# A change to a kernel

A Trainium2 kernel in raw Bass. Each change is traced through the code before it is run; then its result is given, and at the end why.

## The inputs

From the reference program:

~~~python
D_MODEL = 1024
BATCH = 1
SEQ = 512
DEPTH = 1
DEC_BATCH = 8
DEC_SEQ = 1
PAST_LEN = 2048
PAGE_SIZE = 128
MLA_HEADS = 16
Q_LORA = 384
KV_LORA = 256
NOPE_DIM = 64
ROPE_DIM = 32
V_DIM = 64
ROPE_THETA = 10000.0
Q_BLOCK = 128
SM_SCALE = 1.0 / math.sqrt(NOPE_DIM + ROPE_DIM)
SSM_EXPAND = 2
D_INNER = SSM_EXPAND * D_MODEL
SSM_HEAD_DIM = 64
SSM_HEADS = D_INNER // SSM_HEAD_DIM
SSM_GROUPS = 8
HEADS_PER_GROUP = SSM_HEADS // SSM_GROUPS
D_STATE = 128
CONV_W = 4
CONV_DIM = D_INNER + 2 * SSM_GROUPS * D_STATE
SSD_CHUNK = 128
D_FF = 4 * D_MODEL
EPS = 1e-6
IN_SPLITS = (Q_LORA, KV_LORA, ROPE_DIM, D_INNER, CONV_DIM, SSM_HEADS, D_MODEL, D_MODEL)
D_IN_PROJ = sum(IN_SPLITS)
kernel_name = "hybrid_mla_ssd_gated_decode_step"
~~~

The reference program's inputs, by name, type and shape:

~~~text
x_prompt: float32 [1, 512, 1024]
x_sample: float32 [8, 1, 1024]
cache_kv_latent: float32 [1, 160, 128, 256]
cache_k_rope: float32 [1, 160, 128, 32]
state_ssm: float32 [1, 8, 32, 64, 128]
state_conv: float32 [1, 8, 3, 4096]
page_table: int32 [8, 16]
w_in: float32 [1, 1024, 8896]
g_pre_mix: float32 [1, 1024]
g_q: float32 [1, 384]
w_uq: float32 [1, 384, 16, 96]
g_kv: float32 [1, 256]
w_uk: float32 [1, 256, 16, 64]
w_uv: float32 [1, 256, 16, 64]
w_conv: float32 [1, 4, 4096]
b_conv: float32 [1, 4096]
dt_bias: float32 [1, 32]
a_log: float32 [1, 32]
d_skip: float32 [1, 32]
g_ssm: float32 [1, 2048]
w_br_attn: float32 [1, 1024, 1024]
w_br_ssm: float32 [1, 2048, 1024]
w_out: float32 [1, 1024, 1024]
g_post_mix: float32 [1, 1024]
g_pre_mlp: float32 [1, 1024]
w_up: float32 [1, 1024, 4096]
w_down: float32 [1, 4096, 1024]
g_post_mlp: float32 [1, 1024]
~~~

## The kernel

This version passes the check below. Parts that the changes do not touch are left out, as marked.

~~~python
import numpy as np
import concourse.bass as bass
from concourse import mybir
from contextlib import ExitStack
F32 = mybir.dt.float32
F32R = mybir.dt.float32r
I32 = mybir.dt.int32
ALU = mybir.AluOpType
ACT = mybir.ActivationFunctionType
AX = mybir.AxisListType
P = 128
D_MODEL, SEQ, NB = 1024, 512, 8
T = SEQ + NB
HALF = T // 2
PAST, PAGE = 2048, 128
HEADS, Q_LORA, KV_LORA, NOPE, ROPE, V_DIM = 16, 384, 256, 64, 32, 64
D_INNER, SSM_HEADS, GROUPS, STATE, CONV_W = 2048, 32, 8, 128, 4
HPG = SSM_HEADS // GROUPS
CONV_DIM = D_INNER + 2 * GROUPS * STATE
D_FF = 4096
EPS = 1e-6
SM_SCALE = 1.0 / float(np.sqrt(NOPE + ROPE))
NEG = -1e30
CHUNK = 128
NCH = SEQ // CHUNK
KT = D_MODEL // P
TOKT = 65
N_PHYS = 160
PAGES = PAST // PAGE
KPAGE = KV_LORA + ROPE
RAWW = 3 + SEQ + 4 * NB
CONVW = RAWW - 3
# ... lines 33 to 46 stand in the diff
LIN_D = LIN_C + len(FIRST_LIN) + 7 * len(STEADY_LIN) + len(LAST_LIN)
LIN_OV = LIN_D + NB * len(ROW_LIN)
LIN_E = LIN_OV + 1
LIN_F = LIN_E + KT
LIN_N = LIN_F + KT
# ... lines 52 to 60 left out
class Place:
    def __init__(self, index, slot, turn):
        self.index, self.slot, self.turn = index, slot, turn
    def next(self):
        return Place(self.index + 1, 1 - self.slot, self.turn + self.slot)
def fixed(n):
    return Place(n, n % 2, n // 2)
# ... lines 68 to 76 left out
def c_lin(i, name):
    return c_place(LIN_C, FIRST_LIN, STEADY_LIN, LAST_LIN, i, name)
def c_chunk(i, name):
    return c_place(CH_C, FIRST_CH, STEADY_CH, LAST_CH, i, name)
# ... lines 81 to 83 left out
    def link(self, ins):
        self.local += 1
        ins.then_inc(self.sem, 1)
        self.eng.wait_ge(self.sem, self.i * self.per + (self.base + self.local))
# ... lines 88 to 91 left out
        assert self.local == self.per, f"links per iteration: {self.local}, stated {self.per}"
        self.base += trips * self.per
        self.local, self.i, self.per = 0, 0, 0
SMALL = {}
# ... lines 96 to 102 stand in the diff
    pt_done pt_ready pv_done o_ready a_row a_seg a_ecs a_exp y_done state_ready state_out
    yg_ready sqg_ready g_stat g_diag g_val g_hi g_ready z_tanh groups_over
    oa_hi oa_ready pg_k0 pg_k1 pg_r qb_ready sc_done s_bias s_exp  ga_tanh gb_tanh
    bias_row top_row m_row m_col s_own s_mix p_tr p_row o_lat o_row o_sum o_done olat_hi_s olat_ready ov_hi ov_ready mg_val mg_hi mg_ready
    x_sum mix_sum x2_sum acc_sum mix_sq x_again n_stat n_diag x2_val x2_sq h_val h_hi h_ready relu_a f_hi f_ready acc_sq y_val y_out""".split()
def _lay_small():
    at = 0
    for name, n in (("gpre", 8), ("gq", 3), ("gkv", 2), ("gssm", 16), ("gpost", 8), ("gpremlp", 8),
                    ("gpostmlp", 8), ("dskip", 16), ("dtbias", 1), ("alog", 1), ("conv", 8 * 4 * 5)):
# ... lines 112 to 115 left out
def build_layer(nc, d, o):
    ctx = ExitStack()
    with ctx:
# ... lines 119 to 122 left out
        w_stage = sb("w_stage", [P, 2, 1024])
# ... lines 124 to 127 left out
        mid_hi = sb("mid_hi", [P, KT, T], F32R)
        mid_lo = sb("mid_lo", [P, KT, T], F32R)
# ... lines 130 to 136 left out
        ident = sb("ident", [P, P])
# ... lines 138 to 141 left out
        ones = sb("ones", [P, P])
        rows = sb("rows", [P, 2, NCH, SSM_HEADS])
        cs3 = sb("cs3", [SSM_HEADS, SEQ + 16])
# ... lines 145 to 150 left out
        ckv_s = sb("ckv_s", [P, 2, NB])
# ... lines 152 to 155 left out
        diag_flat = sb("diag", [P, T])
# ... lines 157 to 160 left out
        ahead = sb("ahead", [SSM_HEADS, 1])
# ... lines 162 to 169 left out
        sq = part(KT * T, "p (k t) -> p k t", k=KT)
        lat = part(5 * T, "p (k t) -> p k t", k=5)
        dtw = part(5 * T, "p (k t) -> p k t", k=5)
        at[0] = 0
        raw = part(4 * RAWW, "p (k t) -> p k t", k=4)
        Kt = part(2 * T, "p (h t) -> p h t", h=2)
# ... lines 176 to 181 left out
        state = part(256)
# ... lines 183 to 192 left out
        V = part(512, "p (c v) -> p c v", c=NCH)
        Pq = part(1024, "p (u s) -> p u s", u=2)
        PT = part(512)
        sS = part(2048, "p (t b n) -> p t b n", t=2, b=NB)
# ... lines 197 to 221 left out
        lin = ctx.enter_context(nc.psum_tensor("lin", [P, 2, 2, 512], F32))
        Pb = ctx.enter_context(nc.psum_tensor("Pb", [P, 4, 512], F32))
        def small_of(name, k=0):
            a, _ = SMALL[name]
            return small[:, bass.ds(k + a, 1)] if not isinstance(k, int) else small[:, a + k:a + k + 1]
# ... lines 227 to 234 left out
        def spread(ap2, n):
            p_, a_ = ap2.shape
            return ap2.rearrange("p (a o) -> p a o", o=1).to_broadcast([p_, a_, n])
        def repeat(ap2, n):
            p_, a_ = ap2.shape
            return ap2.rearrange("p (o a) -> p o a", o=1).to_broadcast([p_, n, a_])
        S = {n: sem(n) for n in SEMAPHORES}
        block = ctx.enter_context(nc.Block())
        @block.sync
        def _(sp):
# ... lines 245 to 260 left out
            for dst, name in ((small, "small"), (ident, "ident"), (ropet, "ropet"), (amask, "amask"),
                              (smask, "smask")):
                sp.dma_start(dst[:, :], d[name]).then_inc(S["consts_in"], 16)
# ... lines 264 to 281 left out
            sp.wait_ge(S["xc_ready"], 4 * GROUPS)
            sp.wait_ge(S["conv_out"], 16 * GROUPS)
# ... lines 284 to 287 left out
            for n in ("st_out0", "st_out1", "state_out"):
                sp.wait_ge(S[n], 16 * GROUPS)
            sp.wait_ge(S["kpe_out"], 16)
# ... lines 291 to 314 left out
        def _(pool):
            def split(first, last):
                for i in range(0, (last - first) // 2):
                    for j in range(2):
                        slot = (first + j) % 2
                        pool.wait_ge(S["w_hi_done"], i * 2 + (first + j + 1))
# ... lines 321 to 336 left out
        def _(pe):
# ... lines 338 to 343 left out
            def linear(pl, ch, offs, rhs, opens=True, between=None, rhs_ready=None, at_turn=None):
# ... lines 345 to 348 left out
                def passes(k, of):
                    off, (rh, rl) = offs[k], rhs[k]
                    for w, r, p in of:
                        r = (rh, rl)[r]
                        for hf in range(2):
                            mm = pe.matmul(lin[:, pl.slot, hf, 0:HALF], w[:, ch.slot, off:off + P],
# ... lines 355 to 369 left out
                for k in range(n):
                    mm = passes(k, ((w_lo, 0, 2),))
                mm.then_inc(S["lin_done"], 1)
# ... lines 373 to 376 left out
            def statistics(out, src, n):
                for c in range(8):
                    for k in range(n):
                        mm = pe.matmul(out[:, c:c + 1], src[:, k, TOKT * c:TOKT * (c + 1)], ones[:, 0:1],
                                       start=(k == 0), stop=(k == n - 1))
                return mm
            def broadcast_stat(pl):
                free_slot(pl)
                for hf in range(2):
                    mm = pe.matmul(lin[:, pl.slot, hf, 0:HALF], ones[0:TOKT, :], diag[0:TOKT, 4 * hf:4 * hf + 4, :],
                                   start=True, stop=True)
                mm.then_inc(S["lin_done"], 1)
            K8 = [k * P for k in range(KT)]
            pe.wait_ge(S["ones_set"], 1)
            pe.wait_ge(S["consts_in"], 16 * 5)
            pe.wait_ge(S["x_sum"], 1)
            statistics(Pb[0:TOKT, 2, 0:8], sq, 2).then_inc(S["stat_done"], 1)
            pe.wait_ge(S["rstd_diag"], 1)
# ... lines 395 to 415 stand in the diff
                g = i - 1
                def project(name, between=None):
                    if has_in:
                        linear(c_lin(i, name), c_chunk(i, name), K8, act_rhs(), between=between)
                def queries(h):
                    linear(c_lin(i, f"uq{h}"), c_chunk(i, "UQ"), [k * 256 + h * P for k in range(3)],
                           mid_rhs(0, 3), opens=(h == 0))
                def keys():
                    linear(c_lin(i, "uk"), c_chunk(i, "UKV"), [0, P], mid_rhs(3, 2))
                def value_rows():
                    ch, pl = c_chunk(i, "UKV"), c_lin(i, "uv")
                    free_slot(pl)
                    for c in range(NCH):
                        for k in range(2):
# ... lines 430 to 433 left out
                            for n, (x, w) in enumerate(((a, wh), (a, wl), (b, wh))):
                                mm = pe.matmul(lin[:, pl.slot, 0, c * P:(c + 1) * P], x, w,
                                               start=(k == 0 and n == 0), stop=(k == 1 and n == 2))
                    mm.then_inc(S["lin_done"], 1)
                def latent_queries():
                    ch, pl = c_chunk(i, "UKV"), c_lin(i, "ql")
                    free_slot(pl)
                    pe.wait_ge(S["lin_free"], c_lin(i, "uq1").index + 1)
                    for k in range(2):
                        out = lin[:, pl.slot, 0, 16 * k:16 * k + 16]
                        for n, (w, r) in enumerate(((w_hi, qbd_hi), (w_hi, qbd_lo), (w_lo, qbd_hi))):
                            mm = pe.matmul(out, w[:, ch.slot, 256 + k * P:384 + k * P], r[:, :],
# ... lines 446 to 461 stand in the diff
                    keys()
                    value_rows()
                    latent_queries()
                    return
                def scores(u):
# ... lines 467 to 469 left out
                    pe.matmul(Pb[:, pb, 0:(q + 1) * P], Qt[:, h, q * P:(q + 1) * P], Kt[:, h, 0:(q + 1) * P],
                              start=True, stop=False)
                    pe.matmul(Pb[:, pb, q * P:(q + 1) * P], ident[:, :], amask[:, :],
                              start=False, stop=True).then_inc(S["scores"], 1)
                def transposes(u):
                    q, pb = u % 4, u % 2
                    pe.wait_ge(S["prob_ready"], g * 8 + (u + 1))
                    for j in range(q + 1):
                        tr = pe.transpose(Pb[:, 2, j * P:(j + 1) * P], Pq[:, pb, j * P:(j + 1) * P], ident[:, :])
                    tr.then_inc(S["pt_done"], 1)
                def values(u):
                    h, q, pb = u // 4, u % 4, u % 2
                    pe.wait_ge(S["pt_ready"], g * 8 + (u + 1))
                    for j in range(q + 1):
                        mm = pe.matmul(Pb[64 * h:64 * h + 64, pb, 0:P], V[:, j, 64 * h:64 * h + 64],
                                       PT[:, j * P:(j + 1) * P], start=(j == 0), stop=(j == q))
                    mm.then_inc(S["pv_done"], 1)
# ... lines 487 to 498 left out
                def scan_back(c):
                    pe.wait_ge(S["lin_free"], c_lin(i, f"sA{c}").index + 1)
# ... lines 501 to 509 left out
                if g == 0:
                    pe.wait_ge(S["rows_ready"], 1)
                    pe.wait_ge(S["sdec_ready"], 1)
                pe.wait_ge(S["xc_ready"], g * 4 + 4)
                def on_all(name, k):
                    pl = c_lin(i, name)
                    free_slot(pl)
                    for b in range(NB):
                        mm = pe.matmul(lin[:, pl.slot, b // 4, (b % 4) * P:(b % 4 + 1) * P],
                                       xc[:, k, SAMP0 + 4 * b:SAMP0 + 4 * b + 1].to_broadcast([P, P]), ident[:, :],
                                       start=True, stop=True)
                    mm.then_inc(S["lin_done"], 1)
                on_all("bB", 2)
                pe.wait_ge(S["q_ready"], g * 2 + 2)
                pe.wait_ge(S["lin_free"], c_lin(i - 1, "uv").index + 1)
# ... lines 525 to 542 left out
                def group_statistics():
                    pe.wait_ge(S["o_ready"], g * 8 + 8)
                    pe.wait_ge(S["sqg_ready"], g * 2 + 2)
                    statistics(Pb[0:TOKT, 2, 0:8], sqg, 2).then_inc(S["g_stat"], 1)
# ... lines 547 to 569 left out
            def row_scores(b):
# ... lines 571 to 585 left out
                for q in range(4):
                    rows_q = slice(32 * q, 32 * q + 32)
                    for n in range(4):
                        mm = pe.matmul(Pb[32 * n:32 * n + 32, bank, :].rearrange("p (i t) -> p i t", i=4)[:, :, rows_q],
                                       qpb[:, q, :], kT[bank][:, 4 * n:4 * n + 4, 256:KPAGE],
                                       start=False, stop=(q == 3))
                mm.then_inc(S["sc_done"], 1)
# ... lines 593 to 596 left out
            def row_spread(b):
# ... lines 598 to 601 left out
                for i in range(4):
                    tr = pe.transpose(Pb[:, 2, i * P:(i + 1) * P], Pexp[:, i * P:(i + 1) * P], ident[:, :])
                tr.then_inc(S["p_tr"], 1)
            def row_values(b):
# ... lines 606 to 609 left out
                for i in range(4):
                    for n in range(4):
                        mm = pe.matmul(Pb[32 * n:32 * n + 32, 3, 0:256], PTs[:, i, 32 * n:32 * n + 32],
                                       kr[:, 4 * n + i, :], start=(i == 0), stop=(i == 3))
                mm.then_inc(S["o_lat"], 1)
            def row_merge(b):
# ... lines 616 to 621 left out
                for k in range(2):
                    mm = pe.matmul(Pb[:, 3, 256 + 16 * k:272 + 16 * k], ol_sb[:, k * P:(k + 1) * P], mix_w,
                                   start=True, stop=True)
                mm.then_inc(S["o_sum"], 1)
# ... lines 626 to 636 left out
            for pr in range(8):
# ... lines 638 to 640 left out
                for k in range(2):
# ... lines 642 to 644 left out
                    for n, (w, r) in enumerate(((w_hi, view[0]), (w_hi, view[1]), (w_lo, view[0]))):
                        mm = pe.matmul(lin[:, pl.slot, 0, 16 * pr:16 * pr + 16], w[:, ch.slot, off:off + P], r,
# ... lines 647 to 649 left out
            mm.then_inc(S["lin_done"], 1)
# ... lines 651 to 660 left out
            statistics(Pb[0:TOKT, 0, 0:8], sqsum, 1).then_inc(S["n_stat"], 1)
# ... lines 662 to 664 left out
            statistics(Pb[0:TOKT, 0, 8:16], sqsum, 1).then_inc(S["n_stat"], 1)
# ... lines 666 to 686 left out
            statistics(Pb[0:TOKT, 0, 0:8], sqsum, 1).then_inc(S["n_stat"], 1)
# ... lines 688 to 690 left out
        def _(act):
# ... lines 692 to 694 left out
            def round_chunk(ch):
                act.wait_ge(S[f"w_loaded{ch.slot}"], ch.turn * 16 + 16)
                if not (isinstance(ch.index, int) and ch.index < 2):
                    act.wait_ge(S["w_used"], ch.index - 1)
                act.activation(w_hi[:, ch.slot, :], w_stage[:, ch.slot, :], ACT.Copy).then_inc(S["w_hi_done"], 1)
            for k in range(4):
                act.wait_ge(S[f"x_in{k}"], 16)
                act.activation(sq[:, 2 * k:2 * k + 2, :], x_sb[:, 2 * k:2 * k + 2, :], ACT.Square
                               ).then_inc(S["sq_x"], 1)
            act.wait_ge(S["consts_in"], 16 * 5)
            act.activation(ahead[:, :], small_of("alog")[0:32, :], ACT.Exp).then_inc(S["exp_alog"], 1)
            round_chunk(fixed(0))
# ... lines 707 to 712 stand in the diff
                           bias=small_of("dtbias")[0:32, :]).then_inc(S["dt_raw"], 1)
            for k in range(5):
                round_chunk(fixed(2 + k))
                done(fixed(2 + k))
                act.activation(cols(sq[:, k, :]), lin_cols(fixed(2 + k)), ACT.Square).then_inc(S["lat_sq"], 1)
                if k == 0:
                    act.wait_ge(S["dt_raw"], 1)
# ... lines 720 to 748 stand in the diff
                    if between:
                        between()
                    if has_in:
                        pl = c_lin(i, IN_LIN[k])
                        done(pl)
                        act.activation(raw[:, k, 3:3 + HALF], lin[:, pl.slot, 0, 0:HALF], ACT.Copy)
                        act.activation(raw[:, k, 3 + HALF:3 + SEQ], lin[:, pl.slot, 1, 0:SEQ - HALF], ACT.Copy
                                       ).then_inc(S["raw_act"], 1)
                def z_evac(k):
# ... lines 758 to 773 stand in the diff
                    pl = c_lin(i, f"uq{h}")
                    done(pl)
                    act.activation(cols(Qt[0:64, h, :]), lin_cols(pl, 0, 64), ACT.Copy)
                    act.activation(qbd_hi[64 * h:64 * h + 64, 8 * h:8 * h + 8],
                                   lin[0:64, pl.slot, 1, HALF - NB:HALF], ACT.Copy).then_inc(S["qbd_hi_s"], 1)
                def keys_out():
                    pl = c_lin(i, "uk")
                    done(pl)
                    act.activation(cols(Kt[0:64, 0, :]), lin_cols(pl, 0, 64), ACT.Copy).then_inc(S["k_act"], 1)
                    pl = c_lin(i, "uv")
                    done(pl)
# ... lines 785 to 806 stand in the diff
                    act.wait_ge(S["max_bias"], g * 8 + (u + 1))
                    act.activation(Pq[:, pb, 0:(q + 1) * P], Pb[:, pb, 0:(q + 1) * P], ACT.Exp,
                                   bias=sm[:, 2 + pb:3 + pb], scale=SM_SCALE, accum_out=sm[:, 4 + pb:5 + pb]
                                   ).then_inc(S["exp_done"], 1)
                if has_in:
                    history()
                raw_evac(0)
                exponent(0)
                def weights_out(u):
                    q = u % 4
                    act.wait_ge(S["pt_done"], g * 8 + (u + 1))
                    act.activation(PT[:, 0:(q + 1) * P], Pb[:, 2, 0:(q + 1) * P], ACT.Copy).then_inc(S["pt_ready"], 1)
                def output_out(u):
                    h, q, pb = u // 4, u % 4, u % 2
                    act.wait_ge(S["pv_done"], g * 8 + (u + 1))
                    act.activation(at_g(o_attn[64 * h:64 * h + 64], g)[:, q * P:(q + 1) * P],
                                   Pb[64 * h:64 * h + 64, pb, 0:P], ACT.Copy).then_inc(S["o_ready"], 1)
                for c in range(NCH):
# ... lines 825 to 829 left out
                    act.activation(Brow[:, :], lin[:, pl.slot, 1, 256:384], ACT.Copy).then_inc(S["a_row"], 1)
                    exponent(u + 1)
                    act.wait_ge(S["a_seg"], g * 4 + (c + 1))
                    act.activation(ecs[:, :, :], lin[:, pl.slot, 0, :].rearrange("p (h l) -> p h l", h=HPG),
                                   ACT.Exp).then_inc(S["a_ecs"], 1)
# ... lines 835 to 851 left out
                    if c == 0:
                        for t in range(2):
                            act.wait_ge(S["st_new"], g * 2 + (t + 1))
                            act.dma_start(o["stateT"][:, g * 4 + 2 * t:g * 4 + 2 * t + 2, :, :].rearrange(
                                "b h p n -> (h p) b n"), sS[:, t]).then_inc(S[f"st_out{t}"], 16)
# ... lines 857 to 865 left out
                act.dma_start(o["ssmT"][g], state[:, :]).then_inc(S["state_out"], 16)
# ... lines 867 to 872 left out
                for t in range(2):
                    act.wait_ge(S["g_val"], g * 2 + (t + 1))
                    act.activation(mid_hi[:, 5 + t, :], yT[:, t, :], ACT.Copy).then_inc(S["g_hi"], 1)
# ... lines 876 to 896 left out
            for k in range(KT):
                act.wait_ge(S["lin_done"], LIN_D)
                act.activation(mid_hi[:, k, 0:SEQ], o_attn[:, k, :], ACT.Copy).then_inc(S["oa_hi"], 1)
            act.wait_ge(S["groups_over"], 3)
            for n in ("st_out0", "st_out1", "state_out", "conv_out"):
                act.wait_ge(S[n], 16 * GROUPS)
            act.wait_ge(S["kpe_out"], 16)
# ... lines 904 to 906 left out
            def row(b, last):
# ... lines 908 to 914 left out
                act.activation(sms[:, 4:5], lin[:, pl_of("SN").slot, 1, P:P + 1], ACT.Exp, bias=sms[:, 2:3],
                               scale=-SM_SCALE).then_inc(S["s_mix"], 1)
                act.wait_ge(S["bias_row"], b + 1)
                act.activation(srow[0:1, 192:224], srow[0:1, 160:192], ACT.Exp, scale=SM_SCALE).then_inc(S["s_own"], 1)
# ... lines 919 to 925 left out
                if not last:
                    act.wait_ge(S["o_lat"], b + 1)
                    act.sem_inc(S["act_gate"], 1)
                    load_rows(b + 1, 8, PAGES)
                done(pl_of("gb"))
                act.activation(cols(tg[:, :]), lin_cols(pl_of("gb")), ACT.Tanh, scale=0.5).then_inc(S["gb_tanh"], 1)
# ... lines 932 to 940 left out
            for h in range(2):
                src = lin[64 * h:64 * h + 64, LIN_OV % 2, 0, 0:128].rearrange("p (k b h) -> p k b h", k=8, h=2)
                act.activation(mid_hi[64 * h:64 * h + 64, :, SEQ:T], src[:, :, :, h], ACT.Copy).then_inc(S["ov_hi"], 1)
            for i in range(0, KT // 2):
                for j in range(2):
                    round_chunk(looped(CH_E, 2, i, j + 1))
                    act.wait_ge(S["mg_val"], i * 2 + (j + 1))
                    act.activation(at_g(act_hi, i * 2 + j), etmp[:, j, :], ACT.Copy).then_inc(S["mg_hi"], 1)
# ... lines 949 to 957 left out
            for k in range(KT):
                act.wait_ge(S["h_val"], k + 1)
                act.activation(act_hi[:, k, :], mix[:, k, :], ACT.Copy).then_inc(S["h_hi"], 1)
# ... lines 961 to 987 left out
        def _(dve):
# ... lines 989 to 992 left out
            def inverse_rms(src, mean_scale, signal):
                ms, y, t = st[0:TOKT, 0, :], st[0:TOKT, 1, :], st[0:TOKT, 2, :]
                link(dve.tensor_scalar(ms, src, mean_scale, EPS, ALU.mult, ALU.add))
                link(dve.tensor_single_scalar(y.bitcast(I32), ms.bitcast(I32), 1, ALU.logical_shift_right))
                link(dve.tensor_scalar(y.bitcast(I32), y.bitcast(I32), -1.0, float(0x5f3759df), ALU.mult, ALU.add))
                for _ in range(3):
                    link(dve.tensor_tensor(t, y, y, ALU.mult))
                    link(dve.scalar_tensor_tensor(t, t, -0.5, ms, ALU.mult, ALU.mult))
                    link(dve.scalar_tensor_tensor(y, t, 1.5, y, ALU.add, ALU.mult))
                dve.tensor_tensor(diag[0:TOKT], repeat(ident[0:TOKT, 0:TOKT], 8), spread(y, TOKT), ALU.mult
                                  ).then_inc(signal, 1)
            def normed(n, src, gain, pl, val, hi_of, lo_of, s_val, s_hi, s_ready, base):
                done(pl)
                def low(k):
                    dve.wait_ge(s_hi, base + k + 1)
                    dve.tensor_tensor(lo_of(k), val(k), hi_of(k).bitcast(F32), ALU.subtract).then_inc(s_ready, 1)
                for k in range(n):
                    dve.scalar_tensor_tensor(cols(val(k)), cols(src(k)), gain(k), lin_cols(pl), ALU.mult, ALU.mult
                                             ).then_inc(s_val, 1)
                    if k:
                        low(k - 1)
                low(n - 1)
                dve.nop().then_inc(S["lin_free"], 1)
            dve.memset(ones[:, :], 1.0).then_inc(S["ones_set"], 1)
# ... lines 1017 to 1021 left out
            dve.wait_ge(S["consts_in"], 16 * 5)
# ... lines 1023 to 1025 left out
            dve.wait_ge(S["exp_alog"], 1)
            link(dve.tensor_scalar(ahead[:, :], ahead[:, :], -1.0, None, ALU.mult))
            for k in range(1, 4):
                dve.wait_ge(S["sq_x"], k + 1)
# ... lines 1030 to 1033 left out
            dve.wait_ge(S["stat_done"], 1)
# ... lines 1035 to 1038 left out
            def softplus():
                dve.wait_ge(S["sp_ln"], 1)
                x_, e_, u_, l_, m_ = [dtw[0:32, k, :] for k in range(5)]
                link(dve.tensor_scalar(u_, e_, 1.0, -1.0, ALU.add, ALU.add))
                link(dve.tensor_scalar(m_, u_, 0.0, None, ALU.is_equal))
                link(dve.tensor_tensor(u_, u_, m_, ALU.add))
                link(dve.tensor_tensor(l_, l_, m_, ALU.add))
                link(dve.reciprocal(u_, u_))
                link(dve.tensor_tensor(l_, l_, u_, ALU.mult))
                link(dve.tensor_tensor(l_, l_, e_, ALU.mult))
                link(dve.scalar_tensor_tensor(x_, x_, 0.0, l_, ALU.max, ALU.add))
                link(dve.tensor_scalar(u_[:, 0:SEQ], x_[:, 0:SEQ], ahead[:, :], None, ALU.mult))
                dve.memset(m_[:, 0:CHUNK], 1.0)
                link(dve.tensor_copy(cs3[:, SEQ:SEQ + NB], x_[:, SEQ:T]))
                for c in range(NCH):
                    last = dve.tensor_tensor_scan(cs3[:, CHUNK * c:CHUNK * (c + 1)], m_[:, 0:CHUNK],
                                                  u_[:, CHUNK * c:CHUNK * (c + 1)], 0.0, ALU.mult, ALU.add)
                last.then_inc(S["cs_ready"], 1)
            done(fixed(1))
            link(dve.tensor_tensor(cols(x_sb[64:96, 7, :]), lin_cols(fixed(1), 96, 128), cols(ropet[96:128, :]), ALU.mult))
            link(dve.tensor_tensor(cols(Kt[64:96, 0, :]), lin_cols(fixed(1), 64, 96), cols(ropet[64:96, :]), ALU.mult))
            link(dve.tensor_tensor(Kt[64:96, 0, :], Kt[64:96, 0, :], x_sb[64:96, 7, :], ALU.add))
            dve.tensor_copy(Kt[64:96, 1, :], Kt[64:96, 0, :])
            for h in range(2):
                dve.tensor_copy(Kt[96:128, h, :], Kt[64:96, 0, :])
            dve.wait_ge(S["dt_raw"], 1)
            dve.tensor_copy(kpe_s[64:96, :], Kt[64:96, 0, SEQ:T]).then_inc(S["lin_free"], 1)
            for k in range(5):
# ... lines 1067 to 1093 stand in the diff
                g = i - 1
                def raw_samples(k):
                    if has_in:
                        pl = c_lin(i, IN_LIN[k])
                        done(pl)
                        if k == 0:
                            dve.wait_ge(S["hist_in"], i * 16 + 16)
                        dve.wait_ge(S["raw_act"], i * 4 + (k + 1))
                        dve.tensor_copy(raw[:, k, SAMP0 + 3:RAWW:4], lin[:, pl.slot, 1, HALF - NB:HALF]
                                        ).then_inc(S["lin_free"], 1)
                def z_gate(k):
                    dve.wait_ge(S["z_tanh"], i * 2 + (k + 1))
# ... lines 1106 to 1112 stand in the diff
                    dve.wait_ge(S["lin_free"], c_lin(i, IN_LIN[k]).index + 1)
                    if has_rest:
                        dve.wait_ge(S["xc_ready"], i * 4)
                    link(dve.tensor_scalar(a, raw[:, k, 0:CONVW], tap(0), tap(4), ALU.mult, ALU.add))
                    link(dve.scalar_tensor_tensor(a, raw[:, k, 1:1 + CONVW], tap(1), a, ALU.mult, ALU.add))
# ... lines 1118 to 1125 stand in the diff
                    pl = c_lin(i, f"uq{h}")
                    done(pl)
                    link(dve.tensor_tensor(cols(Qt[64:128, h, :]), lin_cols(pl, 64, 128), cols(ropet[64:128, :]), ALU.mult))
                    dve.wait_ge(S["qbd_hi_s"], i * 2 + (h + 1))
                    dve.tensor_tensor(qbd_lo[64 * h:64 * h + 64, 8 * h:8 * h + 8],
                                      lin[0:64, pl.slot, 1, HALF - NB:HALF],
                                      qbd_hi[64 * h:64 * h + 64, 8 * h:8 * h + 8].bitcast(F32), ALU.subtract
                                      ).then_inc(S["lin_free"], 1)
                    link(dve.tensor_copy(rtmp[64:96, 0:NB], Qt[96:128, h, SEQ:T]))
                    dve.tensor_tensor(qpe_s[64:96, :, i * 2 + h], Qt[64:96, h, SEQ:T], rtmp[64:96, 0:NB], ALU.add
                                      ).then_inc(S["q_ready"], 1)
                def scaled_state(t):
                    dve.wait_ge(S[f"st_in{t}"], i * 16 + 16)
                    dve.tensor_tensor(sS[:, t], sS[:, t], spread(sdec_all[:, i, t, 8:16], STATE), ALU.mult)
                def keys_out():
                    pl = c_lin(i, "uk")
                    done(pl)
                    dve.wait_ge(S["k_act"], i + 1)
                    dve.tensor_copy(cols(Kt[0:64, 1, :]), lin_cols(pl, 64, 128)).then_inc(S["lin_free"], 1)
                    pl = c_lin(i, "uv")
# ... lines 1146 to 1149 left out
                def latents_out():
                    pl = c_lin(i, "ql")
                    done(pl)
                    for k in range(2):
                        cp = dve.tensor_copy(qlat[:, k, :, bass.ds(i * 2, 2)],
# ... lines 1155 to 1179 stand in the diff
                    q, pb = u % 4, u % 2
                    dve.wait_ge(S["scores"], g * 8 + (u + 1))
                    link(dve.reduce_max(sm[:, pb:pb + 1], Pb[:, pb, 0:(q + 1) * P], AX.X))
                    dve.tensor_scalar(sm[:, 2 + pb:3 + pb], sm[:, pb:pb + 1], -SM_SCALE, None, ALU.mult
# ... lines 1184 to 1190 left out
                def scan_front(c):
                    pl = c_lin(i, f"sA{c}")
# ... lines 1193 to 1195 left out
                    dve.tensor_tensor(seg[:, :, :], lin[:, pl.slot, 0, :].rearrange("p (h l) -> p h l", h=HPG),
                                      repeat(smask[:, :], HPG), ALU.min).then_inc(S["a_seg"], 1)
# ... lines 1198 to 1209 left out
                def scan_back(c):
# ... lines 1211 to 1215 left out
                    if c == 0:
                        dve.tensor_copy(state[:, :], Pb[:, 3, 256:512]).then_inc(S["state_ready"], 1)
# ... lines 1218 to 1229 left out
                dve.wait_ge(S["xc_ready"], g * 4 + 4)
# ... lines 1231 to 1234 left out
                for t in range(2):
                    link(dve.tensor_tensor(sT[:, :, :], bB, spread(dtx[:, t, :], STATE), ALU.mult))
                    dve.tensor_tensor(sS[:, t], sS[:, t], sT[:, :, :], ALU.add).then_inc(S["st_new"], 1)
# ... lines 1238 to 1241 left out
                def sample_y(t):
                    pl = c_lin(i, "bC")
                    if t == 0:
                        dve.wait_ge(S["xc_ready"], i * 4)
# ... lines 1246 to 1469 left out
def weight_stream(w_in, w_uq, w_uk, w_uv, w_br_attn, w_br_ssm, w_out, w_up, w_down):
# ... lines 1471 to 1496 left out
    def group_rest(name, g):
# ... lines 1498 to 1501 left out
        elif name == "UKV":
            uk = w_uk[:, 2 * g:2 * g + 2, :].reshape(KV_LORA, P)
            uv = w_uv[:, 2 * g:2 * g + 2, :].reshape(KV_LORA, P)
# ... lines 1505 to 1536 left out
def lay_out(x):
# ... lines 1538 to 1543 left out
    conv = np.concatenate([a["w_conv"][0], a["b_conv"][0][None]], axis=0).T
# ... lines 1545 to 1579 left out
    hist = np.zeros((GROUPS, P, 4, NB, 4), np.float32)
# ... lines 1581 to 1584 left out
def give_back(r, chan):
# ... lines 1586 to 1588 left out
    conv = np.zeros((CONV_DIM, RAWW - SEQ), np.float32)
    conv[chan.reshape(-1)] = r["convT"].transpose(0, 2, 1, 3).reshape(-1, RAWW - SEQ)
    rows = conv[:, 3:].reshape(CONV_DIM, NB, 4)[:, :, 1:4]
# ... lines 1592 to 1609 left out
~~~

## The check

Each version is built for the chip and then run in the instruction-level simulator with its race detector on. The run must end, and the outputs must be finite and agree with the reference within bounds. A version can fail by a data race, a semaphore race, a deadlock, NaN or inf, wrong values, a read of memory that it has not written, or a refusal by the build. The simulator fills memory that was never written with NaN and refuses most reads of bytes that still belong to an earlier tile.

## Change 1, to the kernel above

~~~diff
--- before.py
+++ after.py
@@ -33,14 +33,15 @@
 SAMP0 = SEQ + 3
 IN_LIN = ["x0", "x1", "b", "c", "z0", "z1"]
 S_LIN = [f"s{m}" for m in range(8)]
-FIRST_LIN = IN_LIN + ["uq0", "uq1", "uk", "uv", "ql"]
+FIRST_LIN = ["x0", "x1", "bcq", "b", "c", "bckv", "z0", "z1", "uq0", "uq1", "uk", "uv", "ql"]
+FIRST_CONV = [3, 0, 1, 2]
 STEADY_LIN = (["bB", "x0", "sA0", "x1", "bC", "sA1", "b", "sA2", "c", "sA3", "z0", "z1", "uq0", "bc", "uq1", "uk", "uv", "ql"]
               + S_LIN)
 LAST_LIN = ["bB", "sA0", "bC", "sA1", "sA2", "sA3", "bc"] + S_LIN
 FIRST_CH = IN_LIN + ["UQ", "UKV"]
 STEADY_CH = IN_LIN + ["UQ", "UKV", "SA", "SB"]
 LAST_CH = ["SA", "SB"]
-PRE_LIN = ["bcx", "misc", "q0", "q1", "q2", "kv0", "kv1", "bcq", "bckv"]
+PRE_LIN = ["bcx", "misc", "q0", "q1", "q2", "kv0", "kv1"]
 PRE_CH = ["misc", "q0", "q1", "q2", "kv0", "kv1"]
 ROW_LIN = ["SN", "ga", "gb"]
 LIN_C = len(PRE_LIN)
@@ -96,7 +97,7 @@
 ARENA = 18836
 DMA_SCRATCH = 1024
 SEMAPHORES = """w_loaded0 w_loaded1 w_split w_used w_hi_done dve_chain act_chain lin_done lin_free
-    x_in0 x_in1 x_in2 x_in3 consts_in ones_set pe_gate sp_gate act_gate exp_alog sq_x stat_done rstd_diag norm_val norm_hi act_ready
+    sdec_rhs x_in0 x_in1 x_in2 x_in3 consts_in ones_set pe_gate sp_gate act_gate exp_alog sq_x stat_done rstd_diag norm_val norm_hi act_ready
     dt_raw kpe_ready lat_sq sp_ln cs_ready rows_tr rows_ready kv_val kv_out kpe_out arena_free
     hist_in conv_out raw_act conv_acc conv_tanh xc_ready qbd_hi_s q_ready k_act v_act
     sdec_mm sdec_ready st_in0 st_in1 st_new st_out0 st_out1 scores max_bias exp_done prob_ready
@@ -395,21 +396,19 @@
             broadcast_stat(fixed(0))
             for k in range(6):
                 linear(fixed(1 + k), fixed(k), K8, act_rhs(), rhs_ready=(S["act_ready"], 0) if k == 0 else None)
-            pe.wait_ge(S["cs_ready"], 1)
-            for c in range(NCH):
-                pe.transpose(Pb[:, 3, 32 * c:32 * c + 32], cs3[:, CHUNK * c:CHUNK * (c + 1)], ident[0:32, 0:32])
-            for c in range(NCH):
-                tr = pe.transpose(Pb[:, 3, 128 + 32 * c:160 + 32 * c], dtw[0:32, 0, CHUNK * c:CHUNK * (c + 1)],
-                                  ident[0:32, 0:32])
-            tr.then_inc(S["rows_tr"], 1)
-            pe.wait_ge(S["lat_sq"], 3)
-            statistics(Pb[0:TOKT, 2, 8:16], sq[:, 0:3, :], 3).then_inc(S["stat_done"], 1)
-            pe.wait_ge(S["lat_sq"], 5)
-            statistics(Pb[0:TOKT, 0, 0:8], sq[:, 3:5, :], 2).then_inc(S["stat_done"], 1)
-            pe.wait_ge(S["rstd_diag"], 2)
-            broadcast_stat(fixed(7))
-            pe.wait_ge(S["rstd_diag"], 3)
-            broadcast_stat(fixed(8))
+            def scan_rows():
+                pe.wait_ge(S["cs_ready"], 1)
+                for c in range(NCH):
+                    pe.transpose(Pb[:, 3, 32 * c:32 * c + 32], cs3[:, CHUNK * c:CHUNK * (c + 1)], ident[0:32, 0:32])
+                for c in range(NCH):
+                    tr = pe.transpose(Pb[:, 3, 128 + 32 * c:160 + 32 * c], dtw[0:32, 0, CHUNK * c:CHUNK * (c + 1)],
+                                      ident[0:32, 0:32])
+                tr.then_inc(S["rows_tr"], 1)
+            def latent_statistics():
+                pe.wait_ge(S["lat_sq"], 3)
+                statistics(Pb[0:TOKT, 2, 8:16], sq[:, 0:3, :], 3).then_inc(S["stat_done"], 1)
+                pe.wait_ge(S["lat_sq"], 5)
+                statistics(Pb[0:TOKT, 0, 0:8], sq[:, 3:5, :], 2).then_inc(S["stat_done"], 1)
             def group(i):
                 has_in = not (isinstance(i, int) and i == GROUPS)
                 has_rest = not (isinstance(i, int) and i == 0)
@@ -446,16 +445,21 @@
                                            start=(n == 0), stop=(n == 2))
                     mm.then_inc(S["lin_done"], 1)
                 if not has_rest:
-                    for name in IN_LIN:
-                        project(name)
-                    pe.wait_ge(S["cs_ready"], 1)
-                    pe.wait_ge(S["sp_ln"], 2)
-                    for f in range(GROUPS):
-                        for h in range(HPG):
-                            mm = pe.matmul(Pb[:, 1, 64 * f + 16 * h:64 * f + 16 * h + 16],
-                                           ident[0:32, 4 * f + h:4 * f + h + 1].to_broadcast([32, P]),
-                                           cs3[:, SEQ:SEQ + 16], start=True, stop=True)
-                    mm.then_inc(S["sdec_mm"], 1)
+                    project("x0")
+                    latent_statistics()
+                    project("x1")
+                    scan_rows()
+                    pe.wait_ge(S["rstd_diag"], 2)
+                    broadcast_stat(c_lin(0, "bcq"))
+                    project("b")
+                    project("c")
+                    pe.wait_ge(S["rstd_diag"], 3)
+                    broadcast_stat(c_lin(0, "bckv"))
+                    project("z0")
+                    project("z1")
+                    pe.wait_ge(S["sdec_rhs"], 1)
+                    pe.matmul(Pb[:, 1, :], ones[0:32, :], diag_flat[0:32, 0:SSM_HEADS * 16], start=True, stop=True
+                              ).then_inc(S["sdec_mm"], 1)
                     pe.wait_ge(S["act_ready"], KT + 5)
                     queries(0)
                     queries(1)
@@ -707,6 +711,10 @@
             for k in range(KT):
                 act.wait_ge(S["norm_val"], k + 1)
                 act.activation(act_hi[:, k, :], sq[:, k, :], ACT.Copy).then_inc(S["norm_hi"], 1)
+            act.dma_start(raw[:, :, SAMP0:RAWW], d["hist"][0]).then_inc(S["hist_in"], 16)
+            for t in range(2):
+                act.dma_start(sS[:, t], d["state"][:, 2 * t:2 * t + 2, :, :].rearrange("b h p n -> (h p) b n")
+                              ).then_inc(S[f"st_in{t}"], 16)
             round_chunk(fixed(1))
             done(fixed(1))
             act.activation(cols(dtw[0:32, 0, :]), lin_cols(fixed(1), 0, 32), ACT.Identity,
@@ -720,29 +728,20 @@
                     chain.link(act.activation(dtw[0:32, 1, :], dtw[0:32, 0, :], ACT.Abs))
                     chain.link(act.activation(dtw[0:32, 1, :], dtw[0:32, 1, :], ACT.Exp, scale=-1.0))
                     act.activation(dtw[0:32, 3, :], dtw[0:32, 1, :], ACT.Ln, bias=1.0).then_inc(S["sp_ln"], 1)
-            for k in range(5):
-                act.wait_ge(S["norm_val"], KT + k + 1)
-                act.activation(mid_hi[:, k, :], sq[:, k, :], ACT.Copy).then_inc(S["norm_hi"], 1)
-            act.dma_start(o["kvT"], sq[:, 3:5, :]).then_inc(S["kv_out"], 16)
-            act.dma_start(o["kpeT"], Kt[64:96, 0, :]).then_inc(S["kpe_out"], 16)
-            act.wait_ge(S["cs_ready"], 1)
-            act.activation(cs3[:, SEQ + 8:SEQ + 16], dtw[0:32, 0, SEQ:T], ACT.Exp, scale=ahead[:, :]
-                           ).then_inc(S["sp_ln"], 1)
-            act.wait_ge(S["kv_out"], 16)
-            act.wait_ge(S["rows_ready"], 1)
+            def latents_rounded(first, last):
+                for k in range(first, last):
+                    act.wait_ge(S["norm_val"], KT + k + 1)
+                    act.activation(mid_hi[:, k, :], sq[:, k, :], ACT.Copy).then_inc(S["norm_hi"], 1)
             def group(i):
                 has_in = not (isinstance(i, int) and i == GROUPS)
                 has_rest = not (isinstance(i, int) and i == 0)
                 g = i - 1
                 hist = d["hist"]
                 def history():
-                    if has_rest:
-                        act.wait_ge(S["xc_ready"], i * 4)
-                        act.wait_ge(S["conv_out"], i * 16)
-                        act.dma_start(raw[:, :, SAMP0:RAWW],
-                                      hist[bass.ds(i, 1)].rearrange("a p k c -> p (a k) c")).then_inc(S["hist_in"], 16)
-                    else:
-                        act.dma_start(raw[:, :, SAMP0:RAWW], hist[0]).then_inc(S["hist_in"], 16)
+                    act.wait_ge(S["xc_ready"], i * 4)
+                    act.wait_ge(S["conv_out"], i * 16)
+                    act.dma_start(raw[:, :, SAMP0:RAWW],
+                                  hist[bass.ds(i, 1)].rearrange("a p k c -> p (a k) c")).then_inc(S["hist_in"], 16)
                 def raw_evac(k, between=None):
                     if has_in:
                         round_chunk(c_chunk(i, IN_LIN[k]).next())
@@ -758,16 +757,16 @@
                     pl = c_lin(i, f"z{k}")
                     done(pl)
                     act.activation(cols(sz_of(i, k)), lin_cols(pl), ACT.Tanh, scale=0.5).then_inc(S["z_tanh"], 1)
-                def conv_tanh(k):
-                    act.wait_ge(S["conv_acc"], i * 4 + (k + 1))
+                def conv_tanh(n):
+                    k = n if has_rest else FIRST_CONV[n]
+                    act.wait_ge(S["conv_acc"], i * 4 + (n + 1))
                     act.activation(xc[:, k, :], cacc[:, k, :], ACT.Tanh).then_inc(S["conv_tanh"], 1)
                 def conv_rows_out():
                     act.wait_ge(S["lin_free"], c_lin(i, "c").index + 1)
                     act.dma_start(o["convT"][i], raw[:, :, SEQ:RAWW]).then_inc(S["conv_out"], 16)
                 def state_in():
                     for t in range(2):
-                        if has_rest:
-                            act.wait_ge(S[f"st_out{t}"], i * 16)
+                        act.wait_ge(S[f"st_out{t}"], i * 16)
                         act.dma_start(sS[:, t], d["state"][:, i * 4 + 2 * t:i * 4 + 2 * t + 2, :, :].rearrange(
                             "b h p n -> (h p) b n")).then_inc(S[f"st_in{t}"], 16)
                 def queries_out(h):
@@ -785,22 +784,33 @@
                     act.activation(V[:, 0:2, :], lin[:, pl.slot, 0, 0:256].rearrange("p (c v) -> p c v", c=2), ACT.Copy
                                    ).then_inc(S["v_act"], 1)
                 if not has_rest:
-                    history()
-                    for k in range(4):
-                        raw_evac(k)
-                        if k:
-                            conv_tanh(k - 1)
-                    for k in range(2):
-                        round_chunk(c_chunk(i, f"z{k}").next())
-                        z_evac(k)
-                    conv_tanh(3)
+                    raw_evac(0)
+                    act.wait_ge(S["cs_ready"], 1)
+                    act.activation(cs3[:, SEQ + 8:SEQ + 16], dtw[0:32, 0, SEQ:T], ACT.Exp, scale=ahead[:, :]
+                                   ).then_inc(S["sp_ln"], 1)
+                    raw_evac(1)
+                    latents_rounded(0, 3)
+                    raw_evac(2)
+                    raw_evac(3)
+                    latents_rounded(3, 5)
+                    act.dma_start(o["kvT"], sq[:, 3:5, :]).then_inc(S["kv_out"], 16)
+                    act.dma_start(o["kpeT"], Kt[64:96, 0, :]).then_inc(S["kpe_out"], 16)
+                    round_chunk(c_chunk(i, "z0").next())
+                    z_evac(0)
+                    act.wait_ge(S["kv_out"], 16)
+                    conv_tanh(0)
+                    round_chunk(c_chunk(i, "z1").next())
+                    z_evac(1)
+                    conv_tanh(1)
                     conv_rows_out()
-                    state_in()
+                    conv_tanh(2)
                     round_chunk(c_chunk(i, "UKV"))
                     queries_out(0)
                     queries_out(1)
+                    conv_tanh(3)
                     round_chunk(c_chunk(i, "UKV").next())
                     keys_out()
+                    act.wait_ge(S["rows_ready"], 1)
                     return
                 def exponent(u):
                     q, pb = u % 4, u % 2
@@ -1067,27 +1077,25 @@
                 done(fixed(2 + k))
                 dve.wait_ge(S["lat_sq"], k + 1)
                 dve.tensor_copy(cols(lat[:, k, :]), lin_cols(fixed(2 + k))).then_inc(S["lin_free"], 1)
-                if k == 1:
-                    softplus()
-            dve.wait_ge(S["stat_done"], 2)
-            inverse_rms(Pb[0:TOKT, 2, 8:16], 1.0 / Q_LORA, S["rstd_diag"])
-            normed(3, lambda k: lat[:, k, :], lambda k: small_of("gq", k), fixed(7), lambda k: sq[:, k, :],
-                   lambda k: mid_hi[:, k, :], lambda k: mid_lo[:, k, :],
-                   S["norm_val"], S["norm_hi"], S["act_ready"], KT)
-            dve.wait_ge(S["stat_done"], 3)
-            inverse_rms(Pb[0:TOKT, 0, 0:8], 1.0 / KV_LORA, S["rstd_diag"])
-            normed(2, lambda k: lat[:, 3 + k, :], lambda k: small_of("gkv", k), fixed(8), lambda k: sq[:, 3 + k, :],
-                   lambda k: mid_hi[:, 3 + k, :], lambda k: mid_lo[:, 3 + k, :],
-                   S["norm_val"], S["norm_hi"], S["act_ready"], KT + 3)
-            dve.tensor_copy(ckv_s[:, :, :], sq[:, 3:5, SEQ:T])
-            dve.wait_ge(S["rows_tr"], 1)
-            dve.tensor_scalar(rows[:, 0, :, :].rearrange("p c h -> p (c h)"), Pb[:, 3, 0:128], -1.0, None, ALU.mult)
-            dve.tensor_copy(rows[:, 1, :, :].rearrange("p c h -> p (c h)"), Pb[:, 3, 128:256]
-                            ).then_inc(S["rows_ready"], 1)
-            dve.wait_ge(S["sp_ln"], 2)
-            dve.wait_ge(S["rows_ready"], 1)
-            dve.wait_ge(S["norm_hi"], KT + 5)
-            link(dve.memset(raw[:, :, 0:3], 0.0))
+            softplus()
+            def query_latents():
+                normed(3, lambda k: lat[:, k, :], lambda k: small_of("gq", k), c_lin(0, "bcq"), lambda k: sq[:, k, :],
+                       lambda k: mid_hi[:, k, :], lambda k: mid_lo[:, k, :],
+                       S["norm_val"], S["norm_hi"], S["act_ready"], KT)
+            def key_latents():
+                normed(2, lambda k: lat[:, 3 + k, :], lambda k: small_of("gkv", k), c_lin(0, "bckv"),
+                       lambda k: sq[:, 3 + k, :], lambda k: mid_hi[:, 3 + k, :], lambda k: mid_lo[:, 3 + k, :],
+                       S["norm_val"], S["norm_hi"], S["act_ready"], KT + 3)
+                dve.tensor_copy(ckv_s[:, :, :], sq[:, 3:5, SEQ:T])
+            def scan_rows():
+                dve.wait_ge(S["rows_tr"], 1)
+                dve.tensor_scalar(rows[:, 0, :, :].rearrange("p c h -> p (c h)"), Pb[:, 3, 0:128], -1.0, None, ALU.mult)
+                dve.tensor_copy(rows[:, 1, :, :].rearrange("p c h -> p (c h)"), Pb[:, 3, 128:256]
+                                ).then_inc(S["rows_ready"], 1)
+                dve.wait_ge(S["sp_ln"], 2)
+                dve.tensor_tensor(diag_flat[0:32, 0:SSM_HEADS * 16].rearrange("p (h c) -> p h c", c=16),
+                                  spread(ident[0:32, 0:32], 16), repeat(cs3[:, SEQ:SEQ + 16], SSM_HEADS), ALU.mult
+                                  ).then_inc(S["sdec_rhs"], 1)
             def group(i):
                 has_in = not (isinstance(i, int) and i == GROUPS)
                 has_rest = not (isinstance(i, int) and i == 0)
@@ -1106,7 +1114,8 @@
                     pl = c_lin(i, f"z{k}")
                     dve.scalar_tensor_tensor(cols(sz_of(i, k)), cols(sz_of(i, k)), 1.0, lin_cols(pl),
                                              ALU.add, ALU.mult).then_inc(S["lin_free"], 1)
-                def conv(k):
+                def conv(n):
+                    k = n if has_rest else FIRST_CONV[n]
                     def tap(n):
                         return small_of("conv", i * 20 + (5 * k + n))
                     a = cacc[:, k, :]
@@ -1118,8 +1127,9 @@
                     link(dve.scalar_tensor_tensor(a, raw[:, k, 2:2 + CONVW], tap(2), a, ALU.mult, ALU.add))
                     dve.scalar_tensor_tensor(a, raw[:, k, 3:3 + CONVW], tap(3), a, ALU.mult, ALU.add
                                              ).then_inc(S["conv_acc"], 1)
-                def silu(k):
-                    dve.wait_ge(S["conv_tanh"], i * 4 + (k + 1))
+                def silu(n):
+                    k = n if has_rest else FIRST_CONV[n]
+                    dve.wait_ge(S["conv_tanh"], i * 4 + (n + 1))
                     dve.scalar_tensor_tensor(xc[:, k, :], xc[:, k, :], 1.0, cacc[:, k, :], ALU.add, ALU.mult
                                              ).then_inc(S["xc_ready"], 1)
                 def queries_out(h):
@@ -1155,25 +1165,40 @@
                                              lin[:, pl.slot, 0, 16 * k:16 * k + 16].rearrange("p (h b) -> p b h", h=2))
                     cp.then_inc(S["lin_free"], 1)
                 if not has_rest:
-                    for k in range(4):
-                        raw_samples(k)
-                        if k:
-                            silu(k - 1)
-                        conv(k)
+                    link(dve.memset(raw[:, :, 0:3], 0.0))
+                    raw_samples(0)
+                    dve.wait_ge(S["stat_done"], 2)
+                    inverse_rms(Pb[0:TOKT, 2, 8:16], 1.0 / Q_LORA, S["rstd_diag"])
+                    raw_samples(1)
+                    query_latents()
+                    dve.wait_ge(S["stat_done"], 3)
+                    inverse_rms(Pb[0:TOKT, 0, 0:8], 1.0 / KV_LORA, S["rstd_diag"])
+                    raw_samples(2)
+                    raw_samples(3)
+                    key_latents()
+                    scan_rows()
+                    conv(0)
+                    dve.wait_ge(S["kv_out"], 16)
+                    conv(1)
                     z_gate(0)
-                    z_gate(1)
-                    silu(3)
+                    silu(0)
                     dve.wait_ge(S["sdec_mm"], 1)
                     for h in range(2):
                         src = Pb[64 * h:64 * h + 64, 1, :].rearrange("p (f t h c) -> p f t h c", f=GROUPS, t=2, h=2)
                         cp = dve.tensor_copy(sdec_all[64 * h:64 * h + 64, :, :, :], src[:, :, :, h, :])
                     cp.then_inc(S["sdec_ready"], 1)
                     dve.wait_ge(S["sdec_ready"], 1)
+                    conv(2)
+                    z_gate(1)
+                    silu(1)
+                    queries_out(0)
+                    queries_out(1)
+                    conv(3)
+                    silu(2)
                     for t in range(2):
                         scaled_state(t)
-                    queries_out(0)
-                    queries_out(1)
                     keys_out()
+                    silu(3)
                     latents_out()
                     return
                 def row_max(u):
~~~

### Trace

1. Hunks in order.
 - Tables: `bcq` and `bckv` move from `PRE_LIN` into `FIRST_LIN`, and `FIRST_CONV = [3, 0, 1, 2]` is added (`lin` slots).
 - Semaphores: `sdec_rhs` is added.
 - PE prologue: the scan transposes (Pb bank 3) and latent statistics (banks 2 and 0) become functions.
 - PE group 0: these are interleaved with the projections. The 32 small sdec matmuls become one matmul over `diag_flat` into bank 1.
 - ACT prologue: the `hist` DMA into `raw` and the state DMAs into `sS` are issued early; the latent rounding becomes a function.
 - ACT helpers: `history` and `state_in` lose their group-0 arms; `conv_tanh` is permuted.
 - ACT group 0: new order, with the `kv_out` wait after `z_evac(0)`.
 - DVE prologue: `softplus` moves after the loop; latent and scan work become functions; a `diag_flat` write is added.
 - DVE helpers and group 0: `conv` and `silu` are permuted, new order.

2. Indices. `PRE_LIN` goes 9 to 7 and `FIRST_LIN` goes 11 to 13, so the sum stays 20. Steady entries keep index and slot parity, and `c_lin(i - 1, "uv")` keeps its value. Group 0 becomes x0=7, x1=8, bcq=9, b=10, c=11, bckv=12, z0=13, z1=14, uq0=15, uq1=16, uk=17, uv=18, ql=19. PE issues x0, x1, bcq, b, c, bckv, z0, z1, uq0 and onward: the same order. DVE frees `raw_samples(0)`=8, `raw_samples(1)`=9, `query_latents`=10, samples 2 and 3=11 and 12, `key_latents`=13, `z_gate(0)`=14, `z_gate(1)`=15, then queries 16 and 17. No free is out of order. The counting closes.

3. Does the PE/DVE/ACT circle lock? Chunks: x0=6, x1=7, b=8, c=9, z0=10, z1=11, UQ=12, UKV=13. The ACT loop `round_chunk(fixed(2 + k))` rounds through chunk 6.
 - `raw_evac(0)` rounds 7 with `w_used` at 6, then drains x0. ACT waits `cs_ready`, whose softplus needs only `sp_ln` 1, already issued.
 - PE: x0, then statistics on `lat_sq` 5, x1, then `cs_ready`, then `rstd_diag` 2. DVE produces `rstd_diag` 2 after `raw_samples(0)`, before `raw_samples(1)`. bcq therefore runs.
 - ACT `raw_evac(1)` rounds 8 (`w_used` 7, x0 and earlier done) and drains x1; DVE takes sample 1, then `query_latents`, matched by ACT `latents_rounded(0, 3)`.
 - b needs `lin_free` 9: sample 1. c needs 10: `query_latents`. ACT `raw_evac(2)` and `(3)` round 9 and 10, with `w_used` 8 and 9.
 - DVE gives `rstd_diag` 3 before sample 2. bckv needs `lin_free` 11, which sample 2 gives. z0 needs 12: sample 3. `key_latents` pairs with `latents_rounded(3, 5)`.
 No circle so far.

4. Second half of group 0.
 - ACT rounds z1 (`w_used` 10), drains z0, waits `kv_out`, then `conv_tanh(0)` waits `conv_acc` 1. DVE `conv(0)` comes before its own `kv_out` wait.
 - DVE `z_gate(0)` needs `z_tanh` 1: already before ACT's `conv_tanh(0)`. `silu(0)` needs `conv_tanh` 1.
 - DVE `wait_ge(S["sdec_mm"], 1)`: PE must pass z1, which needs chunk 11 and `lin_free` 13; both are already given. `sdec_rhs` was raised in DVE `scan_rows`. It closes.
 - ACT: UQ rounded (`w_used` 11, z0 consumed), z1 tanh, `conv_tanh(1)` on `conv_acc` 2, then `conv_tanh(2)` on `conv_acc` 3. DVE `conv(2)` follows only `sdec_mm`.
 - DVE `queries_out(h)` needs `qbd_hi_s`, which ACT gives after `conv_tanh(2)`. UKV needs `w_used` 12: z1. uq0 needs `lin_free` 14 and uq1 needs 15, from the two gates.
 - DVE `conv(3)` gives `conv_acc` 4; ACT `conv_tanh(3)` then `keys_out`. DVE `keys_out` waits `k_act`, and `silu(3)` comes after it with `conv_tanh` 4 already issued. No deadlock.

5. Does `conv(n)` read data not yet there? `conv(0)` is k=3: it waits `lin_free` 12, i.e. sample 3 done, which itself waited `raw_act` 4. `conv(1)` is k=0 with `lin_free` 8. History columns: `raw_samples(0)` waits `hist_in` 16. Columns 0:3: `link(dve.memset(raw[:, :, 0:3], 0.0))` precedes. ACT writes columns 3 to 514, the DMA 515 onward: disjoint. All three source pieces are covered. In `silu` and `conv_tanh` the same `FIRST_CONV[n]` picks k, so cacc and xc rows match.

6. `conv_rows_out` now runs while `conv(2)` and `conv(3)` may still read `raw`. Both are reads; the next writer is `history` in group 1, which waits `xc_ready` 4 and `conv_out` 16. Closed.

7. Arena overlap. `sq`, `lat`, `dtw` take 18·520 = 9360 words, then `at[0] = 0` restarts with `raw` (2188) and `Kt` (to 3228). `Kt[64:96, 0]` is written in the prologue and must survive the squares in `sq[:, 0:5]`, so `sq` does not lie below 3228 over it. The start of `sq` is in a left-out line. Hence early `hist` into `raw` at 0..2188 looks clear of `sq`, `lat` and `dtw`.

8. Do xc and cacc overwrite live latents? Their offsets are left out. If they overlay `sq`, the guards are: `conv(0)` after `key_latents` and `scan_rows`; `conv(1)` after `kv_out`; `conv_tanh(0)` after `kv_out`. With Qt, xc, cacc assumed at 3228, 4268, 6444 and `sq` at 4268, `sq[:, 3:5]` would span 5828..6868, meeting xc[3] and cacc[0] but not cacc[3] at 8076: exactly the pair that is guarded, and exactly why 3 goes first. ACT reads of `sq` are ended before `low` by `norm_hi`; the `ckv_s` copy precedes `conv(0)` on DVE, and the `link` waits inside `conv(0)` cover that copy before `conv(1)`.

9. Early `sS` DMA: does `sS` share words with `lat` or `dtw`? It begins at 5532 plus left-out parts; xc and cacc alone take it to about 9884, and seg, ecs, sz, yT and others are unplaced. Under step 8's assumption the early buffers end at 13628. Not decidable from the printed lines; a residual risk, and no printed line shows a conflict.

10. `diag_flat`. The kv `inverse_rms` writes `diag` after `query_latents` did `done(bcq)`, so PE has read it. The sdec operand is written after `done(bckv)`. It covers `[0:32, 0:512]`, as 32 × 16, within T = 520. cs3 columns 512..527: dt by a linked copy, exp by ACT with `sp_ln` 2 awaited. The matmul has K=32 from partition 0, N=512, one bank, `start=True`. Column 16h+c receives cs3[h, c], equal to the old 64f+16h' layout with h = 4f+h'. Values agree. Both DVE inputs start at partition 0.

11. PSUM banks. The Trainium skill's PSUM page makes any two engines in one bank and quadrant a collision. DVE reads bank 2 after `stat_done` 2 while PE writes bank 0; bank 0 is read after `stat_done` 3; PE then writes banks 3 and 1, read after `rows_tr` and `sdec_mm`. In `lin`, DVE samples wait `raw_act` and gates wait `z_tanh`, so ACT and DVE alternate. Closed.

12. Semaphores and removed waits. `st_in` and `hist_in` get one DMA each for group 0, and later ones follow `st_out` and `conv_out` waits, so increments do not mix. The PE wait on `sp_ln` 2 is replaced through `sdec_rhs`; DVE's `norm_hi` wait is held inside `normed`. The `kpeT` DMA follows `norm_val` KT+5, after the Kt writes. ACT `rows_ready` stands at the end of group 0.

13. Forecast. No count, order or bank fault is met. The riskiest new access is the reuse of latent words by `conv(1)` and `conv_tanh(0)`, closed by the two `kv_out` waits; the early `sS` load stays the only unresolved place, where a race would appear. A pass is expected.

Verdict before the run: it passes the check (chance of passing: 82 in 100).

### Result

The version passed the check. It also gave the right result on a Trainium2 chip.

## Why change 1 passed

A near version failed with a data race:

~~~text
RaceCondition: Single-core race (core 0)
READ(w_stage) without proper synchronization with prior op WRITE(w_stage) that updates w_loaded1 to 128, but this READ only waited on w_loaded1 >= 112. The prior op is SDMA packets on HWDGE queue of SP (qSPDynamicHW) engines 0,1,2,3,4,5,6,7,8,9,10,11,12,13,14,15 (#24 on engine 0).
Prior Instruction I-90 :  SP DMACopy wait:S[w_split]>=14 out=[dt.float32@w_stage_set+1024:[[2048, 128], [1, 1024]]] in=[dt.float32@in_wall_set+1966080:[[1024, 128], [1, 1024]]] queue=qSPDynamicHW mode=Copy oob_is_err=True cce_op=AluOpType.bypass single_packet=False ant_dge_precooked=True  update:S[w_loaded1]+=16
[cut]
~~~

From that version to this one:

~~~diff
--- before.py
+++ after.py
@@ -809,7 +809,4 @@
                     queries_out(1)
                     conv_tanh(3)
-                    round_chunk(c_chunk(i, "UKV"))
-                    queries_out(0)
-                    queries_out(1)
                     round_chunk(c_chunk(i, "UKV").next())
                     keys_out()
~~~

The easiest break is the count of weight roundings in the ACT order for group 0. `c_chunk(i, "UKV")` is chunk 13: slot 1, turn 6. `round_chunk` waits `w_loaded1` for 6·16+16 = 112, reads `w_stage` and adds one to `w_hi_done`. In the passing version `round_chunk(c_chunk(i, "UKV"))` stands once, before `queries_out(0)`, and the next rounding is `round_chunk(c_chunk(i, "UKV").next())`.

The near version also had that call, with both `queries_out` calls, after `conv_tanh(3)`. The first rounding allows the split of chunk 13. SP's load then waits `w_split` >= 14 and refills slot 1 with the next chunk of that slot: source offset 1966080 = 15·131072, so chunk 15, raising `w_loaded1` to 128. The repeated rounding still waits only for 112, so nothing orders its read after that load. The message prints both numbers, and a WRITE at `w_stage` +1024, which is slot 1. It does not print the reading instruction; the repeated rounding is the likely one.

The rule comes from the code and is confirmed by the message: a staged chunk is read by ACT once, because that reading permits its slot to be refilled.

The `kv_out` waits order what follows them after the DMA that reads `sq[:, 3:5]`. Which later buffers share those words is not printed; the passing run shows only that no race was found there.

The trace in hindsight. The forecast was right. Steps 3 and 4 decided it by following chunks 7 to 13 through the queues, but they checked waits for deadlock and never the refill of `w_stage`, the fault the near version shows. Step 4 also leaves out the rounding of chunk 14, which waits `w_used` 13, after UQ.
Step 8 is false in "meeting xc[3] and cacc[0]": on its own offsets xc[2] is 5356..5900 and also meets 5828..6868. `conv_tanh(0)` precedes the other tanh writes on ACT after the `kv_out` wait, so xc[2] is covered.
Steps 7, 8 and 9 rested on left-out offsets. The passing run settles step 9's `sS` doubt for the checker, and the chip run gave the right result.

To carry over. When a change reorders roundings of a double-buffered weight stage, list each chunk's rounding and check that it occurs once: a second read waits on the old load count while the slot may already be refilling.
